# A change to a kernel

A Trainium2 kernel in Tile. Each change is traced through the code before it is run; then its result is given, and at the end why.

## The inputs

From the reference program:

~~~python
D_MODEL = 1024
BATCH = 1
SEQ = 256
DEPTH = 2
GRID_W = 64
CTX_LEN = 256
BRANCH_W = 512
N_BRANCH = 3
ML_HEADS = 4
ML_DH = 128
ML_W = ML_HEADS * ML_DH
ML_CHUNK = 64
ML_CONV = 3
DF_HEADS = 4
DF_DQK = 64
DF_DV = 128
DF_W = DF_HEADS * DF_DV
DF_QBLOCK = 128
ROPE_BASE = 10000.0
NA_HEADS = 8
NA_DH = 64
NA_W = NA_HEADS * NA_DH
NA_KH = 8
NA_KW = 16
NA_KBW = 2 * NA_KW
D_FF = 2816
EPS = 1e-6
IN_SIZES = (ML_W, ML_W, ML_W, ML_W, 4 * ML_HEADS,
            2 * DF_HEADS * DF_DQK, 2 * DF_HEADS * DF_DQK, DF_W,
            NA_W, NA_W, NA_W,
            N_BRANCH * D_MODEL)
D_IN = sum(IN_SIZES)
kernel_name = "hybrid_mlstm_diffattn_natten_macaron_dit"
_drawn_inputs = setup_inputs
def setup_inputs(seed: int = 0) -> dict:
    key = jax.random.key(seed)
    ks = jax.random.split(key, 24)
    D = D_MODEL
    def nrm(k, shape, s):
        return jax.random.normal(k, shape, jnp.float32) * s
    ib = nrm(ks[12], (DEPTH, 2, 1, ML_HEADS), 0.1)
    fb = 3.0 + 3.0 * jax.random.uniform(ks[13], (DEPTH, 2, 1, ML_HEADS), jnp.float32)
    return {
        'x': nrm(ks[0], (BATCH, SEQ, D), 1.0),
        'c': nrm(ks[1], (BATCH, D), 1.0),
        'ctx': nrm(ks[2], (BATCH, CTX_LEN, D), 1.0),
        'c_ctx': nrm(ks[3], (D,), 1.0),
        'w_ada': nrm(ks[4], (DEPTH, D, 9 * D), D ** -0.5),
        'b_ada': nrm(ks[5], (DEPTH, 9 * D), 0.02),
        'norm_g': 1.0 + nrm(ks[6], (DEPTH, 3, D), 0.05),
        'ffn_w1': nrm(ks[7], (DEPTH, 2, D, 2 * D_FF), D ** -0.5),
        'ffn_w2': nrm(ks[8], (DEPTH, 2, D_FF, D), D_FF ** -0.5),
        'w_in': nrm(ks[9], (DEPTH, D, D_IN), D ** -0.5),
        'ml_conv_w': nrm(ks[10], (DEPTH, ML_CONV, 2 * ML_W), ML_CONV ** -0.5),
        'ml_conv_b': nrm(ks[11], (DEPTH, 2 * ML_W), 0.02),
        'ml_gate_b': jnp.concatenate([ib, fb], axis=2).reshape(DEPTH, 4 * ML_HEADS),
        'ml_norm_g': 1.0 + nrm(ks[14], (DEPTH, ML_W), 0.05),
        'df_lambda': nrm(ks[15], (DEPTH, 4, DF_DQK), 0.1),
        'df_norm_g': 1.0 + nrm(ks[16], (DEPTH, DF_W), 0.05),
        'na_rel_bias': nrm(ks[17], (DEPTH, NA_HEADS, 2 * NA_KH - 1, 2 * NA_KW - 1), 0.1),
        'w_branch': nrm(ks[18], (DEPTH, N_BRANCH, BRANCH_W, D), BRANCH_W ** -0.5),
        'w_out': nrm(ks[19], (DEPTH, D, D), D ** -0.5),
        'final_g': 1.0 + nrm(ks[20], (D,), 0.05),
    }
def setup_inputs(seed=0):
    import zlib
    import numpy as np
    out = dict(_drawn_inputs(seed))
    spreads = {}
    factors = {'ml_conv_b': 8.0,
     'ml_norm_g': 4.601,
     'df_lambda': 8.0,
     'df_norm_g': 3.489,
     'na_rel_bias': 8.0}
    for name, (base, spread) in spreads.items():
        noise = np.random.default_rng([zlib.crc32(name.encode()), seed]).standard_normal(out[name].shape)
        drawn = base * np.exp(spread * noise) if base else spread * noise
        out[name] = __import__('jax').numpy.asarray(drawn.astype(out[name].dtype))
    for name, factor in factors.items():
        out[name] = (out[name] * factor).astype(out[name].dtype)
    return out
~~~

## The kernel

This version passes the check below. Parts that the changes do not touch are left out, as marked.

~~~python
import math
from contextlib import ExitStack, nullcontext
import numpy as np
import concourse.bass as bass
import concourse.tile as tile
from concourse import mybir
from concourse._compat import with_exitstack
F32 = mybir.dt.float32
F32R = mybir.dt.float32r
AF = mybir.ActivationFunctionType
ALU = mybir.AluOpType
AX = mybir.AxisListType
P = 128
D = 1024
KC = D // P
L = 2
FF = 2816
NF = FF // P
NCTX = 256
NLAT = 256
T = NCTX + NLAT
NT = T // P
EPS = 1e-6
HML = 4
HDF = 4
HNA = 8
SLICES = (slice(0, NCTX), slice(NCTX, T))
W2CUT = (0, 8, 15, 22)
TILE_G = 52
MASKED = -1.0e30
UB = 3
TB = 18
AHEAD = 400
AHEAD_A = 150
class Beside:
    def __init__(self):
        self.now, self.timed, self.count = [], [], 0
    def add(self, gen, steps, ticks):
        self.now.append([gen, steps / max(ticks, 1), 0.0])
    def at(self, gen, ticks):
        self.timed.append([gen, [self.count + t for t in ticks]])
    def tick(self):
        self.count += 1
        for e in list(self.timed):
            while e[1] and e[1][0] <= self.count:
                e[1].pop(0)
                next(e[0], None)
            if not e[1]:
                self.timed.remove(e)
        for e in list(self.now):
            e[2] += e[1]
            while e[2] >= 1.0:
                e[2] -= 1.0
                if next(e[0], "end") == "end":
                    self.now.remove(e)
                    break
    def drain(self, gen=None):
        for e in self.now + self.timed:
            if gen is None or e[0] is gen:
                for _ in e[0]:
                    pass
                (self.now if e in self.now else self.timed).remove(e)
@with_exitstack
def tile_backbone(ctx: ExitStack, tc: tile.TileContext, I, out: bass.AP):
    nc = tc.nc
    mm = nc.tensor.matmul
    ctx.enter_context(tc.manual_schedule(engines={mybir.EngineType.PE}))
    cp = ctx.enter_context(tc.tile_pool(name="cp", bufs=1))
    wp = ctx.enter_context(tc.tile_pool(name="wp", bufs=3))
    hp = ctx.enter_context(tc.tile_pool(name="hp", bufs=1))
    np_ = ctx.enter_context(tc.tile_pool(name="np", bufs=2))
    ps = ctx.enter_context(tc.tile_pool(name="ps", bufs=8, space=bass.MemoryType.PSUM))
    beside = Beside()
    tick = beside.tick
    def psum():
        return ps.tile([P, 512], F32, tag="p", name="p")
    def const(name, shape, eng=None):
        t = cp.tile(shape, F32, name="c_" + name)
        (eng or nc.scalar).dma_start(out=t, in_=I[name])
        return t
    cT = const("cT", [P, KC, 2])
    b_ada = const("b_ada", [P, L, 9, KC])
    norm_g = const("norm_g", [P, L, 3, KC])
    ident = const("ident", [P, P])
    x = cp.tile([P, KC, T], F32, name="x")
    for dt in range(KC):
        nc.scalar.dma_start(out=x[:, dt, :], in_=I["xT"][:, dt, :])
    ones = cp.tile([P, P], F32, name="ones")
    nc.gpsimd.memset(ones, 1.0)
    half = cp.tile([P, 8], F32, name="half")
    nc.gpsimd.memset(half, -0.5)
    modT = [cp.tile([P, 9, 2, KC], F32, name=f"modT{l}") for l in range(L)]
    amod = [cp.tile([P, 3, 2, KC], F32, name=f"amod{l}") for l in range(L)]
    gmod = [cp.tile([P, 3, 2, KC], F32, name=f"gmod{l}") for l in range(L)]
    sc = cp.tile([P, KC, 32], F32, name="sc")
    nc.gpsimd.memset(sc, 0.0)
    pick = cp.tile([P, 2, 32], F32, name="pick")
    nc.gpsimd.memset(pick, 0.0)
    for t in range(2):
        nc.gpsimd.memset(pick[:, t, t:t + 1], 1.0)
    th = cp.tile([P, KC, 2], F32, name="cth")
    nc.scalar.activation(th, cT, AF.Tanh, scale=0.5)
    nc.vector.scalar_tensor_tensor(th, th, 1.0, cT, ALU.add, ALU.mult)
    nc.vector.tensor_scalar_mul(sc[:, :, 0:2], th, 0.5)
    def ada_rows(l, mod, kc):
        raw = wp.tile([P, 1024], F32, tag="raw", name="raw", bufs=4)
        nc.sync.dma_start(out=raw, in_=I["w_ada"][l, kc * P:(kc + 1) * P, mod * D:(mod + 1) * D])
        return raw
    def ada_first(l, mod):
        pa = psum()
        for kc in range(KC):
            raw = ada_rows(l, mod, kc)
            for j in range(4):
                mm(pa[32 * j:32 * j + 32, 0:256], sc[:, kc, :], raw[:, j * 256:(j + 1) * 256],
                   start=kc == 0, stop=kc == KC - 1)
            yield
        yield from ada_end(l, mod, pa)
    def ada(l, mods, pool):
        for mod in mods:
            acc = [pool.tile([P, 1024], F32, tag=tag, name="acc") for tag in ("whi", "wlo")]
            for kc in range(KC):
                raw = ada_rows(l, mod, kc)
                for t in range(2):
                    if kc == 0:
                        nc.vector.tensor_scalar_mul(acc[t], raw, sc[:, kc, t:t + 1])
                    else:
                        nc.vector.scalar_tensor_tensor(acc[t], raw, sc[:, kc, t:t + 1], acc[t], ALU.mult, ALU.add)
                yield
            yield
            pa = psum()
            for t in range(2):
                for j in range(4):
                    mm(pa[32 * j:32 * j + 32, 0:256], pick[:, t, :], acc[t][:, j * 256:(j + 1) * 256],
                       start=t == 0, stop=t == 1)
            yield from ada_end(l, mod, pa)
    def ada_end(l, mod, pa):
        rows = np_.tile([P, 256], F32, tag="rows", name="rows", bufs=1)
        nc.scalar.copy(rows, pa[:, 0:256])
        yield
        pt = psum()
        for q in range(2):
            nc.tensor.transpose(pt[:, q * P:(q + 1) * P], rows[:, q * P:(q + 1) * P], ident)
        v = pt[:, 0:256].rearrange("p (q j c) -> p j q c", q=2, j=4)
        for cls in range(2):
            nc.vector.tensor_tensor(
                modT[l][:, mod, cls, :].rearrange("p (j q) -> p j q", j=4), v[:, :, :, cls],
                b_ada[:, l, mod, :].rearrange("p (j q) -> p j q", j=4), ALU.add)
        which, what = divmod(mod, 3)
        if what == 1:
            for cls in range(2):
                nc.vector.scalar_tensor_tensor(amod[l][:, which, cls, :], modT[l][:, mod, cls, :], 1.0,
                                               norm_g[:, l, which, :], ALU.add, ALU.mult)
        elif what == 2:
            nc.vector.tensor_scalar_mul(gmod[l][:, which], modT[l][:, mod], 0.5 if which == 1 else 0.25)
    def split(hi, lo, src):
        nc.scalar.copy(hi, src)
        nc.vector.tensor_sub(lo, src, hi.bitcast(F32))
    def weights(src, n=1024, extra=None, soon=False):
        raw = wp.tile([P, 1024], F32, tag="raw", name="raw", bufs=4)
        nc.sync.dma_start(out=raw[:, :n], in_=src)
        hi = (extra or wp).tile([P, 1024], F32R, tag="whi", name="whi")
        lo = (extra or wp).tile([P, 1024], F32R, tag="wlo", name="wlo")
        with tc.high_priority(offset=AHEAD) if soon else nullcontext():
            split(hi[:, :n], lo[:, :n], raw[:, :n])
        return hi, lo
    def three(dst, w, wat, a, aat, start, stop):
        mm(dst, w[0][:, wat], a[1][:, aat[0], aat[1]], start=start, stop=False)
        mm(dst, w[0][:, wat], a[0][:, aat[0], aat[1]], start=False, stop=False)
        mm(dst, w[1][:, wat], a[0][:, aat[0], aat[1]], start=False, stop=stop)
    def dense(pt, w, k0, a, at, first, last, n=KC):
        for k in range(n):
            three(pt[:, at], w, slice(k * P, (k + 1) * P), a, (k0 + k, at), first and k == 0, last and k == n - 1)
            tick()
    def split_pair(name):
        return (hp.tile([P, KC, T], F32R, tag="hhi", name="hhi"),
                hp.tile([P, KC, T], F32R, tag="hlo", name="hlo"))
    ssq = cp.tile([P, T], F32, name="ssq")
    def square_sum(dt, cs):
        if dt == 0:
            nc.scalar.activation(ssq[:, cs], x[:, dt, cs], AF.Square)
            return
        sq = np_.tile([P, 256], F32, tag="sq", name="sq", bufs=2)
        nc.scalar.activation(sq, x[:, dt, cs], AF.Square)
        nc.vector.tensor_tensor(ssq[:, cs], ssq[:, cs], sq, ALU.add)
    def rstd_rows(cs):
        n = (cs.stop - cs.start) // P
        p1 = psum()
        for t in range(n):
            mm(p1[:, t:t + 1], ssq[:, cs.start + t * P:cs.start + (t + 1) * P], ones[:, 0:1], start=True, stop=True)
        r = np_.tile([P, 4], F32, tag="r", name="r")
        dg = np_.tile([P, 2, P], F32, tag="dg", name="dg", bufs=1)
        with tc.high_priority(offset=AHEAD):
            nc.vector.tensor_scalar(r[:, :n], p1[:, :n], 1.0 / D, EPS, ALU.mult, ALU.add)
            nc.gpsimd.tensor_tensor(r[:, :n], r[:, :n], half[:, :n], ALU.pow)
            for t in range(n):
                nc.vector.tensor_scalar_mul(dg[:, t, :], ident, r[:, t:t + 1])
        yield
        p2 = psum()
        for t in range(n):
            mm(p2[:, t * P:(t + 1) * P], ones, dg[:, t, :], start=True, stop=True)
        yield p2
    def norm_mod(l, which, h, cls, scaled=None):
        cs = SLICES[cls]
        rows = rstd_rows(cs)
        yield next(rows)
        rb = next(rows)
        yield
        us = []
        def scale(kc):
            u = scaled[:, kc, cs] if scaled else np_.tile([P, 256], F32, tag="u", name="u", bufs=UB)
            nc.vector.scalar_tensor_tensor(u, x[:, kc, cs], amod[l][:, which, cls, kc:kc + 1], rb[:, 0:256],
                                           ALU.mult, ALU.mult)
            us.append(u)
        if scaled:
            for kc in range(KC):
                scale(kc)
            yield
        for kc in range(KC):
            if not scaled:
                scale(kc)
            shift = modT[l][:, 3 * which, cls, kc:kc + 1]
            nc.scalar.activation(h[0][:, kc, cs], us[kc], AF.Identity, bias=shift)
            nc.vector.scalar_tensor_tensor(h[1][:, kc, cs], us[kc], shift, h[0][:, kc, cs].bitcast(F32),
                                           ALU.add, ALU.subtract)
        yield
    def residual(l, which, dt, pt, cls, nxt):
        cs = SLICES[cls]
        with tc.high_priority(offset=AHEAD) if dt >= KC - 2 else nullcontext():
            nc.vector.scalar_tensor_tensor(x[:, dt, cs], pt[:, cs], gmod[l][:, which, cls, dt:dt + 1],
                                           x[:, dt, cs], ALU.mult, ALU.add)
            if nxt:
                square_sum(dt, cs)
    def norm_begin(l, which, h, before):
        if before is None:
            with tc.tile_pool(name="first", bufs=1) as fp:
                scaled = fp.tile([P, KC, T], F32, name="scaled")
                g, g1 = (norm_mod(l, which, h, c, scaled) for c in (0, 1))
                vec = ada_first(l, 3 * which)
                for f in (g, g1, vec, vec, vec, vec, g, g1, g, g1):
                    next(f)
                for _ in vec:
                    pass
                next(g)
                next(g1)
            return g1
        g, g1 = norm_mod(l, which, h, 0), norm_mod(l, which, h, 1)
        beside.at(g, (5, 12, 12, 12))
        for k in range(3):
            before(k)
        beside.drain(g)
        return g1
    stack = {}
    def open_pool(name):
        e = stack["pool"] = ExitStack()
        return e.enter_context(tc.tile_pool(name=name, bufs=1, reuse_waits="tile"))
    def close_pool():
        stack.pop("pool").close()
    late = {}
    def load_late():
        if late:
            return
        def load(name, shape):
            t = late[name] = cp.tile(shape, F32, name="c_" + name)
            tc.keep_in_program_order(nc.sync.dma_start(out=t, in_=I[name]))
            return t
        nsel0 = load("nsel", [P, 64])
        for name, shape in (("tri", [P, 2, P]), ("cosT", [P, 256]), ("sinT", [P, 256]), ("nmask", [P, 64]),
                            ("final_g", [P, KC])):
            load(name, shape)
        nsel = late["nselr"] = cp.tile([P, 64], F32R, name="nselr")
        nc.vector.tensor_copy(nsel, nsel0)
        nlam = late["nlam"] = cp.tile([P, L], F32, name="nlam")
        lv = wp.tile([P, 1024], F32, tag="raw", name="lv", bufs=4)[:, 0:L * 256].rearrange(
            "p (l v d) -> p l v d", l=L, v=4)
        tc.keep_in_program_order(
            nc.sync.dma_start(out=lv, in_=I["df_lam"].unsqueeze(0).to_broadcast([P, L, 4, 64])))
        nc.vector.tensor_tensor(lv[:, :, 0::2, :], lv[:, :, 0::2, :], lv[:, :, 1::2, :], ALU.mult)
        ls = cp.tile([P, L, 2], F32, name="ls")
        nc.vector.tensor_reduce(out=ls, in_=lv[:, :, 0::2, :], axis=AX.X, op=ALU.add)
        nc.scalar.activation(ls, ls, AF.Exp)
        for l in range(L):
            li = 0.8 - 0.6 * math.exp(-0.3 * l)
            nc.vector.tensor_sub(nlam[:, l:l + 1], ls[:, l, 1:2], ls[:, l, 0:1])
            nc.vector.tensor_scalar_add(nlam[:, l:l + 1], nlam[:, l:l + 1], -li)
    def ada_all(vectors, pool):
        for l, m in vectors:
            yield from ada(l, (m,), pool)
    def ffn(l, i, classes, out_classes_next, before, vectors):
        which = 2 * i
        cs = slice(SLICES[classes[0]].start, SLICES[classes[-1]].stop)
        both = len(classes) == 2
        h = split_pair("h")
        w1 = I["w1"][l, i]
        w2 = I["w2"][l, i]
        gen = None
        if both:
            gen = norm_begin(l, which, h, before)
        else:
            for _ in norm_mod(l, which, h, classes[0]):
                pass
        pool = open_pool(f"ff{l}{i}")
        ghi = pool.tile([P, NF, T], F32R, name="ghi")
        glo = pool.tile([P, NF, T], F32R, name="glo")
        def act(j, pa, pb):
            g = pool.tile([P, T], F32, tag="g", name="g", bufs=1)[:, cs]
            nc.scalar.activation(g, pa[:, cs], AF.Tanh, scale=0.5)
            nc.vector.scalar_tensor_tensor(g, g, 1.0, pa[:, cs], ALU.add, ALU.mult)
            nc.vector.tensor_tensor(g, g, pb[:, cs], ALU.mult)
            split(ghi[:, j, cs], glo[:, j, cs], g)
        def w1_unit(k, **kw):
            return weights(w1[k], **kw)
        if both:
            ws = [w1_unit(k, extra=pool if k == 3 else None, soon=k < 2) for k in range(4)]
            pts = [psum() for _ in range(4)]
            beside.at(gen, (5, 12, 12, 12))
            for cls in (0, 1):
                if cls:
                    beside.drain(gen)
                at = SLICES[cls]
                for k in (0, 2):
                    for kc in range(KC):
                        for n in (k, k + 1):
                            three(pts[n][:, at], ws[n], slice(kc * P, (kc + 1) * P), h, (kc, at), kc == 0, kc == KC - 1)
                            tick()
                    if cls == 1:
                        act(k // 2, pts[k], pts[k + 1])
        load_late()
        beside.add(ada_all(vectors, pool), 10 * len(vectors), 480 if both else 300)
        for j in range(2 if both else 0, NF):
            pts = []
            for k in (2 * j, 2 * j + 1):
                w = w1_unit(k)
                pts.append(psum())
                dense(pts[-1], w, 0, h, cs, True, True)
            act(j, *pts)
        g = (ghi, glo)
        cuts = list(zip(W2CUT, W2CUT[1:]))
        def unit(dt, u, extra=None):
            a, b = cuts[u]
            return weights(w2[dt][:, a * P:b * P], (b - a) * P, extra)
        def run(pt, w, u, at):
            a, b = cuts[u]
            dense(pt, w, a, g, at, a == 0, b == NF, b - a)
        def whole(dt):
            pt = psum()
            for u in range(len(cuts)):
                run(pt, unit(dt, u), u, cs)
            for cls in classes:
                residual(l, which, dt, pt, cls, cls in out_classes_next)
        if not both:
            for dt in range(KC):
                whole(dt)
            beside.drain()
            close_pool()
            return None
        for dt in range(KC - 2):
            whole(dt)
        beside.drain()
        p6, p6t, p7 = psum(), psum(), psum()
        for u in range(2):
            w = unit(6, u)
            run(p6, w, u, SLICES[0])
            run(p6t, w, u, SLICES[1])
        w6 = unit(6, 2, pool)
        c, t = SLICES
        run(p6, w6, 2, c)
        residual(l, which, 6, p6, 0, 0 in out_classes_next)
        w7 = [unit(7, u) for u in range(3)]
        for u in range(3):
            run(p7, w7[u], u, c)
        residual(l, which, 7, p7, 0, 0 in out_classes_next)
        def end(k):
            run(p7, w7[k], k, t)
            if k == 2:
                residual(l, which, 7, p7, 1, 1 in out_classes_next)
                run(p6t, w6, 2, t)
                residual(l, which, 6, p6t, 1, 1 in out_classes_next)
                close_pool()
        return end
    def mixers(l, before):
        full = l < L - 1
        c0 = 0 if full else NCTX
# ... lines 383 to 393 left out
        def small(shape, tag, bufs=2):
            return mp.tile(shape, F32, tag=tag, name=tag, bufs=bufs)
        def t2k(name):
            return mp.tile([P, T], F32, tag="t2k", name=name, bufs=TB)
        def loaded(name, shape, src):
            t = mp.tile(shape, F32, name=name)
            nc.scalar.dma_start(out=t, in_=src)
            return t
# ... lines 402 to 406 left out
        def proj(tile_i, cs):
            w = weights(wf[tile_i])
            pt = psum()
            dense(pt, w, 0, h, cs, True, True)
            return pt
        def v_part(pts, w, u, ts):
            for k2 in range(2):
                kc = 2 * u + k2
                wat = slice(k2 * 512, (k2 + 1) * 512)
                for t in ts:
                    at = slice(t * P, (t + 1) * P)
                    mm(pts[t], h[0][:, kc, at], w[1][:, wat], start=kc == 0, stop=False)
                    mm(pts[t], h[0][:, kc, at], w[0][:, wat], start=False, stop=False)
                    mm(pts[t], h[1][:, kc, at], w[0][:, wat], start=False, stop=kc == KC - 1)
                    tick()
        def proj_v(vi):
            pts = [psum() for _ in range(NT)]
            for u in range(4):
                v_part(pts, weights(wv[vi, u]), u, range(NT))
            return pts
        def v_tile(name, ones_too=False):
            v = mp.tile([P, NT, HML, 132], F32, tag="v", name=name, bufs=2)
            if ones_too:
                nc.gpsimd.memset(v[:, :, :, 128:132], 1.0)
            return v
        def pow_rstd(ss, n):
            nc.vector.tensor_scalar(ss, ss, 1.0 / n, EPS, ALU.mult, ALU.add)
            nc.gpsimd.tensor_tensor(ss, ss, half[:, 0:4], ALU.pow)
        def transposed(tiles):
            pt = psum()
            for k, a in enumerate(tiles):
                nc.tensor.transpose(pt[:, k * P:(k + 1) * P], a, ident)
            return pt
        def later(gen, n):
            for _ in range(n):
                yield
            yield from gen
        def spread(products, aux=None, steps=1, ticks=1):
            if aux:
                beside.add(aux, steps, ticks)
            for f in products:
                f()
            if aux:
                beside.drain(aux)
        ysum = mp.tile([P, KC, T], F32, name="ysum")
        def gate(i, dt, tag="tg"):
            pg = proj(28 + i * KC + dt, qc)
            t = t2k("tg2") if tag == "t2k" else mp.tile([P, T], F32, tag="tg", name="tg", bufs=2)
            nc.scalar.activation(t[:, qc], pg[:, qc], AF.Tanh, scale=0.5)
            return t
        def branch(i, d2, oT, tgs, y=None):
            w = weights(I["wb"][l, i, d2])
            for k2 in range(2):
# ... lines 460 to 470 left out
                if y:
                    split(y[0][:, dt, qc], y[1][:, dt, qc], ysum[:, dt, qc])
        def merge(i, d2, oT, between=None):
            tgs = [gate(i, 2 * d2 + k2) for k2 in range(2)]
            if between:
                between()
            branch(i, d2, oT[0], tgs)
        def out_pair():
            return (mp.tile([P, 4, T], F32R, tag="ohi", name="ohi", bufs=1),
                    mp.tile([P, 4, T], F32R, tag="olo", name="olo", bufs=1))
# ... lines 481 to 497 left out
        for t, pt in enumerate(pv1):
# ... lines 499 to 505 left out
        def rev(a):
            return a.rearrange("p (s t) -> p s t", s=2)[:, :, ::-1]
        def fwd(a):
            return a.rearrange("p (s t) -> p s t", s=2)
# ... lines 510 to 514 left out
        def scan(a, op):
            b = t2k("scan")
            d = 1
            while d < T:
                nc.vector.tensor_copy(b[0:64, 0:d], a[0:64, 0:d])
                nc.vector.tensor_tensor(b[0:64, d:T], a[0:64, d:T], a[0:64, 0:T - d], op)
                a, b = b, (a if d > 1 else t2k("scan2"))
                d *= 2
            return a
# ... lines 524 to 531 left out
        mt2 = mp.tile([P, T], F32R, name="mt2")
# ... lines 533 to 540 left out
        ztT = mp.tile([P, NT, 4, HML], F32, name="ztT")
        em = mp.tile([P, NT, 2, HML], F32, name="em")
        def gates_done():
            pz = transposed([zt[:, t * P:(t + 1) * P] for t in range(NT)])
            nc.vector.tensor_copy(ztT, pz.rearrange("p (t g c) -> p t g c", t=NT, g=4)[:, :, :, 0:HML])
            nc.scalar.activation(em, ztT[:, :, 2:4, :], AF.Exp, scale=-1.0)
# ... lines 547 to 563 left out
        def ml_qk(hd):
            qk[hd] = (conv_silu(proj(hd, qc), hd, qc), conv_silu(proj(4 + hd, allc), 4 + hd, allc))
# ... lines 566 to 570 left out
        hs = {b: mp.tile([P, HML, P], F32, tag="hs", name="hs", bufs=4) for b in qts}
        hss = {b: mp.tile([P, 4], F32, tag="hss", name="hss", bufs=4) for b in qts}
        qscale = 0.25 * 128 ** -0.5
        def in_runs(bs):
            runs = []
            for b in bs:
                if runs and runs[-1][1] == b:
                    runs[-1][1] = b + 1
                else:
                    runs.append([b, b + 1])
            return [slice(b0 * P, b1 * P) for b0, b1 in runs]
# ... lines 582 to 635 left out
        def normed(hs, hss):
            for b in qts:
                pow_rstd(hss[b], P)
                nc.vector.tensor_tensor(hs[b], hs[b], hss[b].unsqueeze(2).to_broadcast([P, HML, P]), ALU.mult)
        def ml_out(oT):
            tos = []
            for hd in range(HML):
                po = proj(8 + hd, qc)
                to = t2k("to")
                nc.scalar.activation(to[:, qc], po[:, qc], AF.Tanh, scale=0.5)
                tos.append(to)
            for hd, to in enumerate(tos):
                pt = transposed([hs[b][:, hd, :] for b in qts])
                v = t2k("ov")[:, qc]
                nc.vector.tensor_scalar_mul(v, pt[:, 0:nq], mg[:, hd:hd + 1])
                nc.vector.scalar_tensor_tensor(v, to[:, qc], 1.0, v, ALU.add, ALU.mult)
                split(oT[0][:, hd, qc], oT[1][:, hd, qc], v)
        def t2r(name):
            return mp.tile([P, T], F32R, tag="t2k", name=name, bufs=TB)
        def halves(pt, cs, key):
            two = [t2r("st") for _ in range(2)]
            rest = t2r("rest") if key else None
            for j, t in enumerate(two):
                own, other = slice(64 * j, 64 * j + 64), slice(64 - 64 * j, 128 - 64 * j)
                nc.scalar.copy(t[own, cs], pt[own, cs])
                if key:
                    nc.scalar.copy(t[other, cs], pt[own, cs])
                nc.vector.tensor_sub((rest[own, cs] if key else t[other, cs]), pt[own, cs], t[own, cs].bitcast(F32))
            return two + [rest] if key else two
        def qk_scores(pS, q, k, j, bb, nk):
            own = slice(64 * j, 64 * j + 64)
            mm(pS[:, 0:nk], q[j][own, bb], k[2][own, 0:nk], start=True, stop=False)
            mm(pS[:, 0:nk], q[j][:, bb], k[j][:, 0:nk], start=False, stop=True)
        def rope(pt):
            lat = SLICES[1]
            t = mp.tile([P, 256], F32, tag="rt", name="rt", bufs=1)
            for g in range(4):
                nc.scalar.copy(t[32 * g:32 * g + 32], pt[32 * (g ^ 1):32 * (g ^ 1) + 32, lat])
            nc.vector.tensor_tensor(t, t, sinT, ALU.mult)
            nc.vector.tensor_tensor(pt[:, lat], pt[:, lat], cosT, ALU.mult)
            nc.vector.tensor_tensor(pt[:, lat], pt[:, lat], t, ALU.add)
        def df_qk(hd):
            got = []
            for ti, cs in ((12 + hd, qc), (16 + hd, allc)):
                pt = proj(ti, cs)
                rope(pt)
                got.append(halves(pt, cs, ti >= 16))
            qk[hd] = got
        ds, dss = {}, {}
        def piped(stages, items):
            state = {}
            for step in range(len(items) + len(stages) - 1):
                for s, f in enumerate(stages):
                    n = step - s
                    if 0 <= n < len(items):
                        with tc.high_priority(offset=AHEAD_A):
                            state[n] = f(items[n], state.get(n))
                        yield
        def df_head(hd):
            q, k = qk.pop(hd)
            def scores(b, _):
                bb = slice(b * P, (b + 1) * P)
                nk = T if b >= 2 else NCTX
                es = []
                mx = small([P, 2], "dmx", 4)
                sm = small([P, 2], "dsm", 4)
                pSs = [psum(), psum()]
                for j in range(2):
                    qk_scores(pSs[j], q, k, j, bb, nk)
                for j, pS in enumerate(pSs):
                    nc.vector.reduce_max(out=mx[:, j:j + 1], in_=pS[:, 0:nk], axis=AX.X)
                    nc.vector.tensor_scalar_mul(mx[:, j:j + 1], mx[:, j:j + 1], -0.125)
                    e = t2k("de")
                    nc.scalar.activation(e[:, 0:nk], pS[:, 0:nk], AF.Exp, bias=mx[:, j:j + 1], scale=0.125,
                                         accum_out=sm[:, j:j + 1])
                    es.append(e)
                nc.vector.reciprocal(sm, sm)
                nc.vector.tensor_tensor(sm[:, 1:2], sm[:, 1:2], nlam[:, l:l + 1], ALU.mult)
                nc.vector.tensor_scalar_mul(es[0][:, 0:nk], es[0][:, 0:nk], sm[:, 0:1])
                nc.vector.scalar_tensor_tensor(es[0][:, 0:nk], es[1][:, 0:nk], sm[:, 1:2], es[0][:, 0:nk],
                                               ALU.mult, ALU.add)
                return es
            def turned(b, es):
                nk = T if b >= 2 else NCTX
                p, pT = es
                pt = transposed([p[:, a * P:(a + 1) * P] for a in range(nk // P)])
                nc.scalar.copy(pT[:, 0:nk], pt[:, 0:nk])
                return pT
            def read(b, pT):
                nk = T if b >= 2 else NCTX
                po = psum()
                for a in range(nk // P):
                    mm(po[:, 0:P], pT[:, a * P:(a + 1) * P], vdv[:, a, hd * P:(hd + 1) * P],
                       start=a == 0, stop=a == nk // P - 1)
                junk = small([P, P], "junk", 1)
                nc.scalar.activation(junk, po[:, 0:P], AF.Square, accum_out=dss[b][:, hd:hd + 1])
                nc.vector.tensor_copy(ds[b][:, hd, :], po[:, 0:P])
            return piped((scores, turned, read), list(qts))
        def df_out(oT):
            for hd in range(HDF):
                pt = transposed([ds[b][:, hd, :] for b in qts])
                nc.scalar.mul(oT[0][:, hd, qc], pt[:, 0:nq], dfg[:, hd:hd + 1])
                nc.vector.scalar_tensor_tensor(oT[1][:, hd, qc], pt[:, 0:nq], dfg[:, hd:hd + 1],
                                               oT[0][:, hd, qc].bitcast(F32), ALU.mult, ALU.subtract)
        relb = I["relb"]
        def na_bias(b, hp2):
# ... lines 742 to 753 left out
        def na_qk(hp2):
            got = []
            for ti, cs in ((20 + hp2, qc), (24 + hp2, allc)):
                got.append(halves(proj(ti, cs), cs, ti >= 24))
            qk[hp2] = got
# ... lines 759 to 782 left out
            def turned(b, es):
                nk = T if b >= 2 else NCTX
                got = []
                for e in es:
                    pt = transposed([e[:, a * P:(a + 1) * P] for a in range(nk // P)])
                    pT = t2k("nT")
                    nc.scalar.copy(pT[:, 0:nk], pt[:, 0:nk])
                    got.append(pT)
                return got
            def read(b, pTs):
                nk = T if b >= 2 else NCTX
                po = psum()
                for j, pT in enumerate(pTs):
                    hd = 2 * hp2 + j
                    for a in range(nk // P):
                        mm(po[:, 64 * j:64 * j + 64], pT[:, a * P:(a + 1) * P], vnv[:, a, hd * 64:(hd + 1) * 64],
                           start=a == 0, stop=a == nk // P - 1)
                two = slice(2 * hp2, 2 * hp2 + 2)
                nc.vector.tensor_tensor(ns[b][:, two, :], po[:, 0:128].rearrange("p (h d) -> p h d", h=2),
                                        nsum[b][:, two].unsqueeze(2).to_broadcast([P, 2, 64]), ALU.mult)
            return piped((scores, turned, read), list(qts))
        def na_out(oT):
            for k in range(4):
                pt = transposed([ns[b][:, 2 * k:2 * k + 2, :].rearrange("p h d -> p (h d)") for b in qts])
                nc.scalar.copy(oT[0][:, k, qc], pt[:, 0:nq])
                nc.vector.tensor_sub(oT[1][:, k, qc], pt[:, 0:nq], oT[0][:, k, qc].bitcast(F32))
        def do(f, *a):
            return lambda: f(*a)
# ... lines 811 to 814 left out
        for t, pt in enumerate(proj_v(1)):
# ... lines 816 to 822 left out
        for b in qts:
            ds[b] = mp.tile([P, HML, P], F32, tag="hs", name="ds", bufs=4)
            dss[b] = mp.tile([P, 4], F32, tag="hss", name="dss", bufs=4)
# ... lines 826 to 829 left out
        def na_v():
            for t, pt in enumerate(proj_v(2)):
                nc.scalar.copy(vnv[:, t, 0:512], pt)
        spread([do(merge, 0, 3, oT), na_v], df_head(3), 3 * nb, 50)
        normed(ds, dss)
# ... lines 835 to 837 left out
        for b in qts:
            ns[b] = mp.tile([P, HNA, 64], F32, tag="hs", name="ns", bufs=4)
# ... lines 840 to 842 left out
        tgs = []
        spread([do(merge, 1, 3, oT)] + [lambda dt=dt: tgs.append(gate(2, dt, "t2k")) for dt in range(6)],
               na_pair(3), 3 * nb, 60)
        tgs.append(gate(2, 6, "t2k"))
        oT = [out_pair()]
        na_out(oT[0])
        tgs.append(gate(2, 7, "t2k"))
        y = split_pair("y")
        for d2 in range(4):
            branch(2, d2, oT[0], tgs[2 * d2:2 * d2 + 2], y)
        beside.drain()
        def out_tile(dt, pt, w, at):
            dense(pt, w, 0, y, at, True, True)
        for dt in range(KC - 3 if full else KC):
            pt = psum()
            out_tile(dt, pt, weights(I["wo"][l, dt]), qc)
            for cls in (0, 1) if full else (1,):
                residual(l, 1, dt, pt, cls, True)
        if not full:
            close_pool()
            return None
        rest = []
        for dt in range(KC - 3, KC):
            rest.append((dt, psum(), weights(I["wo"][l, dt])))
            out_tile(*rest[-1], SLICES[0])
            residual(l, 1, dt, rest[-1][1], 0, True)
        def end(k):
            dt, pt, w = rest[k]
            out_tile(dt, pt, w, SLICES[1])
            residual(l, 1, dt, pt, 1, True)
            if k == 2:
                close_pool()
        return end
    for _ in ada_first(0, 1):
        pass
    for dt in range(KC):
        for cls in (0, 1):
            square_sum(dt, SLICES[cls])
    end = None
    for l in range(L):
        last = l == L - 1
        end = ffn(l, 0, (0, 1), (0, 1), end, [(l, m) for m in ((3, 4, 5, 6, 7, 8) if last else (2, 3, 4, 5, 6, 7))])
        end = mixers(l, end)
        end = ffn(l, 1, (1,) if last else (0, 1), (0, 1), end,
                  [] if last else [(l, 8), (l + 1, 0), (l + 1, 1), (l + 1, 2)])
    rows = rstd_rows(SLICES[1])
    next(rows)
    rb = next(rows)
    for kc in range(KC):
        o = x[:, kc, SLICES[1]]
        nc.vector.scalar_tensor_tensor(o, o, late["final_g"][:, kc:kc + 1], rb[:, 0:256], ALU.mult, ALU.mult)
        (nc.scalar if kc % 2 else nc.sync).dma_start(out=out[kc * P:(kc + 1) * P, :], in_=o)
def _rope():
    t = np.arange(NLAT)
    row = (t // 64).astype(np.float32)
    col = (t % 64).astype(np.float32)
    fr = (np.float32(10000.0) ** (-np.arange(0, 32, 2, dtype=np.float32) / np.float32(32))).astype(np.float32)
    ang = np.concatenate([row[:, None] * fr, col[:, None] * fr], axis=-1).astype(np.float32)
    return np.cos(ang).T.astype(np.float32), np.sin(ang).T.astype(np.float32)
def _constants():
    eye = np.eye(P, dtype=np.float32)
    s = np.arange(P)
    tri = np.zeros((P, 2, P), np.float32)
    tri[:, 0, :] = np.where(s[:, None] <= s[None, :], 0.0, MASKED)
    tri[:, 1, :] = np.where(s[:, None] >= s[None, :], 0.0, MASKED)
    cos, sin = _rope()
    cosT = np.tile(cos, (4, 1))
    sinT = np.concatenate([-sin, sin, -sin, sin], axis=0)
    nsel = np.concatenate([-np.eye(64, dtype=np.float32)] * 2, axis=0)
    c = np.arange(64)
    lo = np.clip(c - 8, 0, 48)
    ok = (c[None, :] >= lo[:, None]) & (c[None, :] < lo[:, None] + 16)
    nmask = np.tile(np.where(ok, 0.0, MASKED).astype(np.float32), (2, 1))
    return dict(ident=eye, nsel=nsel, tri=tri, cosT=cosT, sinT=np.ascontiguousarray(sinT), nmask=nmask)
def _layout(i):
    a = {k: np.asarray(v) for k, v in i.items()}
    o = {}
    def cols(v, *lead):
        return np.ascontiguousarray(np.moveaxis(v.reshape(*v.shape[:-1], -1, P), -1, 0))
    o["xT"] = np.ascontiguousarray(
        np.concatenate([a["ctx"][0], a["x"][0]], 0).T.reshape(KC, P, T).transpose(1, 0, 2))
    o["cT"] = np.ascontiguousarray(np.stack([a["c_ctx"], a["c"][0]], -1).reshape(KC, P, 2).transpose(1, 0, 2))
    o["w_ada"] = np.ascontiguousarray(a["w_ada"])
    o["b_ada"] = cols(a["b_ada"]).reshape(P, L, 9, KC)
    o["norm_g"] = cols(a["norm_g"])
    o["final_g"] = cols(a["final_g"])
    def blocks(w, n):
        lead = w.shape[:-2]
        k = w.shape[-2] // P
        w = w.reshape(*lead, k, P, n, P)
        m = len(lead)
        return np.ascontiguousarray(np.moveaxis(w, (m + 2, m + 1, m, m + 3), (m, m + 1, m + 2, m + 3))).reshape(
            *lead, n, P, k * P)
# ... lines 936 to 946 left out
    at = 2064
# ... lines 948 to 973 left out
def kernel(**inputs):
# ... lines 975 to 978 left out
    for name, a in _layout(inputs).items():
        arrays[f"in_{name}"] = a
        aps[name] = nc.dram_tensor(f"in_{name}", a.shape, mybir.dt.from_np(a.dtype), kind="ExternalInput").ap()
    out = nc.dram_tensor("out_0", (D, NLAT), F32, kind="ExternalOutput").ap()
# ... lines 983 to 987 left out
~~~

## The check

Each version is built for the chip and then run in the instruction-level simulator with its race detector on. The run must end, and the outputs must be finite and agree with the reference within bounds. A version can fail by a data race, a semaphore race, a deadlock, NaN or inf, wrong values, a read of memory that it has not written, or a refusal by the build. The simulator fills memory that was never written with NaN and refuses most reads of bytes that still belong to an earlier tile. Tile gives a tile its slot at its first write; tiles of one tag take their slots in the order in which the code first writes them, while other ready work may be reordered; a deadlock over slots is found when the kernel is built.

## Change 1, to the kernel above

~~~diff
--- before.py
+++ after.py
@@ -31,7 +31,8 @@
 UB = 3
 TB = 18
 AHEAD = 400
-AHEAD_A = 150
+FIRST = 6
+COLD = ((8, 10, 12, 14, 16, 17), (16, 18, 20, 22, 23, 24))
 class Beside:
     def __init__(self):
         self.now, self.timed, self.count = [], [], 0
@@ -60,6 +61,19 @@
                 for _ in e[0]:
                     pass
                 (self.now if e in self.now else self.timed).remove(e)
+class Joined:
+    def __init__(self, pool, n, m):
+        self.pool, self.n, self.m = pool, n, m
+        self.a, self.b = pool.tile([P, m, T], F32R, name="head"), None
+    def before(self, dtype, shape):
+        return self.pool.tile(shape, dtype, tag="tail", name="room", bufs=1)
+    def __getitem__(self, key):
+        p, k, t = key
+        if k < self.m:
+            return self.a[p, k, t]
+        if self.b is None:
+            self.b = self.pool.tile([P, self.n - self.m, T], F32R, tag="tail", name="tail", bufs=1)
+        return self.b[p, k - self.m, t]
 @with_exitstack
 def tile_backbone(ctx: ExitStack, tc: tile.TileContext, I, out: bass.AP):
     nc = tc.nc
@@ -78,13 +92,13 @@
         t = cp.tile(shape, F32, name="c_" + name)
         (eng or nc.scalar).dma_start(out=t, in_=I[name])
         return t
-    cT = const("cT", [P, KC, 2])
-    b_ada = const("b_ada", [P, L, 9, KC])
-    norm_g = const("norm_g", [P, L, 3, KC])
-    ident = const("ident", [P, P])
+    cT = const("cT", [P, KC, 2], nc.sync)
     x = cp.tile([P, KC, T], F32, name="x")
     for dt in range(KC):
-        nc.scalar.dma_start(out=x[:, dt, :], in_=I["xT"][:, dt, :])
+        nc.sync.dma_start(out=x[:, dt, :], in_=I["xT"][:, dt, :])
+    b_ada = const("b_ada", [P, L, 9, KC], nc.gpsimd)
+    norm_g = const("norm_g", [P, L, 3, KC], nc.gpsimd)
+    ident = const("ident", [P, P], nc.gpsimd)
     ones = cp.tile([P, P], F32, name="ones")
     nc.gpsimd.memset(ones, 1.0)
     half = cp.tile([P, 8], F32, name="half")
@@ -106,15 +120,33 @@
         raw = wp.tile([P, 1024], F32, tag="raw", name="raw", bufs=4)
         nc.sync.dma_start(out=raw, in_=I["w_ada"][l, kc * P:(kc + 1) * P, mod * D:(mod + 1) * D])
         return raw
-    def ada_first(l, mod):
+    def ada_first(l, mod, part, room):
         pa = psum()
-        for kc in range(KC):
-            raw = ada_rows(l, mod, kc)
-            for j in range(4):
-                mm(pa[32 * j:32 * j + 32, 0:256], sc[:, kc, :], raw[:, j * 256:(j + 1) * 256],
-                   start=kc == 0, stop=kc == KC - 1)
+        c0 = mod * D + part * 512
+        for k2 in range(KC // 2):
+            raw = room[:, k2, :]
+            nc.sync.dma_start(out=raw.rearrange("p (k c) -> p k c", k=2),
+                              in_=I["w_ada"][l, k2 * 256:(k2 + 1) * 256, c0:c0 + 512].rearrange("(k p) c -> p k c", k=2))
+            for k in range(2):
+                kc = 2 * k2 + k
+                for j in range(4):
+                    mm(pa[32 * j:32 * j + 32, 0:P], sc[:, kc, :], raw[:, k * 512 + j * P:k * 512 + (j + 1) * P],
+                       start=kc == 0, stop=kc == KC - 1)
             yield
-        yield from ada_end(l, mod, pa)
+        rows = np_.tile([P, 256], F32, tag="rows", name="rows", bufs=1)[:, 0:P]
+        with tc.high_priority(offset=AHEAD):
+            nc.scalar.copy(rows, pa[:, 0:P])
+        yield
+        pt = psum()
+        nc.tensor.transpose(pt[:, 0:P], rows, ident)
+        ks = slice(4 * part, 4 * part + 4)
+        v = pt[:, 0:P].rearrange("p (j c) -> p j c", j=4)
+        with tc.high_priority(offset=AHEAD):
+            for cls in range(2):
+                nc.vector.tensor_tensor(modT[l][:, mod, cls, ks], v[:, :, cls], b_ada[:, l, mod, ks], ALU.add)
+                if mod % 3 == 1:
+                    nc.vector.scalar_tensor_tensor(amod[l][:, mod // 3, cls, ks], modT[l][:, mod, cls, ks], 1.0,
+                                                   norm_g[:, l, mod // 3, ks], ALU.add, ALU.mult)
     def ada(l, mods, pool):
         for mod in mods:
             acc = [pool.tile([P, 1024], F32, tag=tag, name="acc") for tag in ("whi", "wlo")]
@@ -155,11 +187,10 @@
     def split(hi, lo, src):
         nc.scalar.copy(hi, src)
         nc.vector.tensor_sub(lo, src, hi.bitcast(F32))
-    def weights(src, n=1024, extra=None, soon=False):
+    def weights(src, n=1024, extra=None, soon=False, room=None):
         raw = wp.tile([P, 1024], F32, tag="raw", name="raw", bufs=4)
         nc.sync.dma_start(out=raw[:, :n], in_=src)
-        hi = (extra or wp).tile([P, 1024], F32R, tag="whi", name="whi")
-        lo = (extra or wp).tile([P, 1024], F32R, tag="wlo", name="wlo")
+        hi, lo = room or ((extra or wp).tile([P, 1024], F32R, tag=tag, name=tag) for tag in ("whi", "wlo"))
         with tc.high_priority(offset=AHEAD) if soon else nullcontext():
             split(hi[:, :n], lo[:, :n], raw[:, :n])
         return hi, lo
@@ -199,29 +230,22 @@
         for t in range(n):
             mm(p2[:, t * P:(t + 1) * P], ones, dg[:, t, :], start=True, stop=True)
         yield p2
-    def norm_mod(l, which, h, cls, scaled=None):
+    def norm_part(l, which, h, kc, cls, rb):
+        cs = SLICES[cls]
+        u = np_.tile([P, 256], F32, tag="u", name="u", bufs=UB)
+        nc.vector.scalar_tensor_tensor(u, x[:, kc, cs], amod[l][:, which, cls, kc:kc + 1], rb, ALU.mult, ALU.mult)
+        shift = modT[l][:, 3 * which, cls, kc:kc + 1]
+        nc.scalar.activation(h[0][:, kc, cs], u, AF.Identity, bias=shift)
+        nc.vector.scalar_tensor_tensor(h[1][:, kc, cs], u, shift, h[0][:, kc, cs].bitcast(F32),
+                                       ALU.add, ALU.subtract)
+    def norm_mod(l, which, h, cls):
         cs = SLICES[cls]
         rows = rstd_rows(cs)
         yield next(rows)
         rb = next(rows)
         yield
-        us = []
-        def scale(kc):
-            u = scaled[:, kc, cs] if scaled else np_.tile([P, 256], F32, tag="u", name="u", bufs=UB)
-            nc.vector.scalar_tensor_tensor(u, x[:, kc, cs], amod[l][:, which, cls, kc:kc + 1], rb[:, 0:256],
-                                           ALU.mult, ALU.mult)
-            us.append(u)
-        if scaled:
-            for kc in range(KC):
-                scale(kc)
-            yield
         for kc in range(KC):
-            if not scaled:
-                scale(kc)
-            shift = modT[l][:, 3 * which, cls, kc:kc + 1]
-            nc.scalar.activation(h[0][:, kc, cs], us[kc], AF.Identity, bias=shift)
-            nc.vector.scalar_tensor_tensor(h[1][:, kc, cs], us[kc], shift, h[0][:, kc, cs].bitcast(F32),
-                                           ALU.add, ALU.subtract)
+            norm_part(l, which, h, kc, cls, rb[:, 0:256])
         yield
     def residual(l, which, dt, pt, cls, nxt):
         cs = SLICES[cls]
@@ -231,18 +255,6 @@
             if nxt:
                 square_sum(dt, cs)
     def norm_begin(l, which, h, before):
-        if before is None:
-            with tc.tile_pool(name="first", bufs=1) as fp:
-                scaled = fp.tile([P, KC, T], F32, name="scaled")
-                g, g1 = (norm_mod(l, which, h, c, scaled) for c in (0, 1))
-                vec = ada_first(l, 3 * which)
-                for f in (g, g1, vec, vec, vec, vec, g, g1, g, g1):
-                    next(f)
-                for _ in vec:
-                    pass
-                next(g)
-                next(g1)
-            return g1
         g, g1 = norm_mod(l, which, h, 0), norm_mod(l, which, h, 1)
         beside.at(g, (5, 12, 12, 12))
         for k in range(3):
@@ -293,14 +305,15 @@
         w1 = I["w1"][l, i]
         w2 = I["w2"][l, i]
         gen = None
-        if both:
+        cold = both and not before
+        if both and before:
             gen = norm_begin(l, which, h, before)
-        else:
+        elif not both:
             for _ in norm_mod(l, which, h, classes[0]):
                 pass
         pool = open_pool(f"ff{l}{i}")
         ghi = pool.tile([P, NF, T], F32R, name="ghi")
-        glo = pool.tile([P, NF, T], F32R, name="glo")
+        glo = Joined(pool, NF, 6) if cold else pool.tile([P, NF, T], F32R, name="glo")
         def act(j, pa, pb):
             g = pool.tile([P, T], F32, tag="g", name="g", bufs=1)[:, cs]
             nc.scalar.activation(g, pa[:, cs], AF.Tanh, scale=0.5)
@@ -309,7 +322,49 @@
             split(ghi[:, j, cs], glo[:, j, cs], g)
         def w1_unit(k, **kw):
             return weights(w1[k], **kw)
-        if both:
+        def cold_start(n):
+            rooms = glo.before(F32, [P, KC, 1024])
+            scale, shift = ([ada_first(l, 3 * which + what, part, rooms[:, 4 * (1 - what):4 * (1 - what) + 4, :])
+                             for part in (0, 1)] for what in (1, 0))
+            for dt in range(KC):
+                for at in SLICES:
+                    square_sum(dt, at)
+            rows = [rstd_rows(at) for at in SLICES]
+            next(scale[0])
+            for r in rows:
+                next(r)
+            rb = []
+            for r in rows:
+                next(scale[0])
+                rb.append(next(r)[:, 0:256])
+            for g in (scale[0], shift[0]):
+                for _ in g:
+                    pass
+            ws = []
+            for k in range(n):
+                at = 6 + 4 * k
+                room = [ghi[:, a:a + 2, :].rearrange("p a t -> p (a t)") for a in (at, at + 2)] if k < 4 else None
+                ws.append(w1_unit(k, room=room, soon=k < 2))
+            pts = [psum() for _ in range(n)]
+            beside.at(scale[1], COLD[0])
+            beside.at(shift[1], COLD[1])
+            for part, order in enumerate(((0, 2, 4), (4, 0, 2))):
+                if part:
+                    beside.drain()
+                for kc in range(4 * part, 4 * part + 4):
+                    for cls in (0, 1):
+                        norm_part(l, which, h, kc, cls, rb[cls])
+                for k in order:
+                    for kc in range(4 * part, 4 * part + 4):
+                        for j in (k, k + 1):
+                            three(pts[j], ws[j], slice(kc * P, (kc + 1) * P), h, (kc, slice(0, T)),
+                                  kc == 0, kc == KC - 1)
+                            tick()
+                    if part:
+                        act(k // 2, pts[k], pts[k + 1])
+        if cold:
+            cold_start(FIRST)
+        elif both:
             ws = [w1_unit(k, extra=pool if k == 3 else None, soon=k < 2) for k in range(4)]
             pts = [psum() for _ in range(4)]
             beside.at(gen, (5, 12, 12, 12))
@@ -326,7 +381,7 @@
                         act(k // 2, pts[k], pts[k + 1])
         load_late()
         beside.add(ada_all(vectors, pool), 10 * len(vectors), 480 if both else 300)
-        for j in range(2 if both else 0, NF):
+        for j in range(FIRST // 2 if cold else 2 if both else 0, NF):
             pts = []
             for k in (2 * j, 2 * j + 1):
                 w = w1_unit(k)
@@ -688,7 +743,7 @@
                 for s, f in enumerate(stages):
                     n = step - s
                     if 0 <= n < len(items):
-                        with tc.high_priority(offset=AHEAD_A):
+                        with tc.high_priority(offset=150):
                             state[n] = f(items[n], state.get(n))
                         yield
         def df_head(hd):
@@ -873,11 +928,6 @@
             if k == 2:
                 close_pool()
         return end
-    for _ in ada_first(0, 1):
-        pass
-    for dt in range(KC):
-        for cls in (0, 1):
-            square_sum(dt, SLICES[cls])
     end = None
     for l in range(L):
         last = l == L - 1
~~~

### Trace

1. The hunks, in order.
- Constants: `AHEAD_A` goes; `FIRST = 6` and the tick lists `COLD` come in.
- `Joined`: `glo` becomes a `head` of 6 columns plus a lazily made `tail` of 16; tag "tail" (bufs=1) is shared with `room`.
- Constant loads move to the sync and gpsimd queues; fp32 to fp32, no cast.
- `ada_first`: one 512-column part per call, staged in `room`; PSUM tiles `pa`, `pt`; writes `modT`, `amod` at `ks`.
- `weights`: optional `room` for hi/lo.
- `norm_part` is split out; `scaled` and the "first" pool go.
- `ffn`: `cold_start(6)` for l=0, i=0; six "p" tiles; `ghi` columns as weight room; the j loop starts at 3.
- `offset=150` is the old value inlined.
- The top-level `ada_first` and `square_sum` move into `cold_start`.

2. SBUF. `room` is 8·1024·4 = 32768 bytes, `tail` 16·512·4 = 32768, `head` 6·2048 = 12288. The sum 45056 equals the old `glo`, 22·2048. With `extra=None` in the cold path, units 4 and 5 take two of the three wp "whi"/"wlo" slots. No growth.

3. Arithmetic of `ada_first`. The DMA source `(k p) c -> p k c` puts row 256·k2+128·k+p on partition p, so `kc = 2 * k2 + k` matches `sc[:, kc, :]`. The destination splits only the free axis. `pa[32j+c, f]` holds column c0+128j+f; after the transpose `pt[f, 32j+c]`, and `v[:, j, cls]` is chunk 4·part+j, which is `ks`. Each j is its own quadrant and `start=kc == 0` opens each. All 128 rows of `pa[:, 0:P]` are written, since `sc` has 32 columns. The indices agree.

4. Sharing of `rooms`. `scale` (what=1, mod 1) uses rows 0:4, `shift` (what=0, mod 0) rows 4:8. Part 1 reloads the rows that part 0 read; the accesses are to one tile and its history orders them. The last reads of `room` are the matmuls of `shift[1]` at tick 22. `tail` is first written by `act(6, ...)`, far later, so the one slot is free. `act(0..2)` use `head`, k < 6.

5. `ghi` as room. k=0..3 give `at` = 6, 10, 14, 18, covering columns 6:22, 1024 elements each for hi and lo. The cold `act` calls write columns 2, 0, 1. Column 6 is overwritten at j=6, after all cold matmuls. No overlap in time.

6. Who writes `modT`/`amod` before `norm_part`? Part 0 reads kc 0..3, written by `scale[0]` and `shift[0]`, both run to the end first. `scale[0]` has five yields; three `next` calls precede the `for`. Part 1 reads kc 4..7 after `beside.drain()`. Six ticks per list cover five yields and the final section; part 0 has 3·4·2 = 24 ticks, and the last entry is 24. `ssq` is written by `square_sum` before `rstd_rows`.

7. PSUM slots: tag "p", `bufs=8`, one bank a tile. First writes in code order before the dense loop: `pa`(scale0), `p1`(0), `p1`(1), `p2`(0), `p2`(1), `pt`, `pa`(shift0), `pt`. All but the two `p2` are released by short reads. When do the `p2` go? `rb.append(next(r)[:, 0:256])` are views of them, and `norm_part(..., rb[cls])` reads them for kc 4..7 in part 1. Both stay live through the whole of part 0. In the old code the `scaled` path read `rb` for all kc at once and released it.

8. Part 0 by ticks, `order` (0, 2, 4), eight ticks per k.
- Ticks 1, 2: `pts[0]`, `pts[1]` written. Live: 2 + 2 = 4.
- Tick 8: `pa`(scale1) written: 5.
- Ticks 9, 10: `pts[2]`, `pts[3]`: 7.
- Ticks 10, 12, 14: remaining matmuls of scale1.
- Tick 16: `beside.timed` holds scale first, so `nc.scalar.copy(rows, pa[:, 0:P])` is traced, then `pa`(shift1) gets its first matmul: it takes the eighth slot; once the copy ends, scale1's slot frees: 7.
- Before tick 17: `pts[4]` written: 8 (two `p2`, five `pts`, `pa`(shift1)).
- Tick 17: `nc.tensor.transpose(pt[:, 0:P], rows, ident)` of scale1 needs a ninth slot.

9. Can any of the eight be released before that transpose? 
- `p2`(0), `p2`(1): their last readers are `norm_part` for kc 4..7, which read `amod[l][:, which, cls, kc:kc + 1]`, written from this same `pt`. They depend on the transpose.
- `pts[0..4]`: released by `act`, after `kc == KC - 1`, which needs `h[:, 7]` from those same `norm_part` calls.
- `pa`(shift1): released by its `nc.scalar.copy(rows, ...)` at tick 23, after its matmuls at ticks 18, 20, 22.

10. Could those shift1 matmuls run ahead of the stalled transpose as other ready work? They need no new slot, so suppose they do. The copy still writes a new tile `np_.tile([P, 256], F32, tag="rows", name="rows", bufs=1)`. The single "rows" slot holds scale1's `rows`, written at tick 16, whose only reader is the stalled transpose. So the copy has no slot, and `pa`(shift1) is never released. Independently, `tc.manual_schedule(engines={mybir.EngineType.PE})` is in force for PE.

11. Could the order of first writes differ? `pa`(shift1) at tick 16 and `pts[4]` both precede `pt`(scale1) in code order, and all carry tag "p", so they take their slots first. The cycle is: transpose needs a "p" slot; the only slot not behind the transpose's result belongs to `pa`(shift1); its release needs the "rows" slot; that slot needs the transpose.

12. A second count, without the "rows" link. After tick 17, `pts[5]` is written: two `p2` plus six `pts` are eight tiles. `pt`(shift1) at tick 24 then needs a ninth, and all eight wait on `modT[l][:, 0, cls, 4:8]`, which comes from that `pt`: the `pts` through `h`, and `p2` at least through the three "u" slots (`UB = 3`), each held until its `shift` is read, so only three of the eight scale operations could run. With `pa`(shift1) live as well, `pts[5]` itself is already the ninth tile. The shortage holds either way.

13. Remaining places. `three(pts[j], ...)` writes 512 fp32 columns, one bank, `start` at kc 0, one group per bank. The j loop from `FIRST // 2` = 3 continues after acts 0..2. `dense(pt, w, a, g, ...)` indexes `glo[:, k, at]` with integer k, which `Joined.__getitem__` serves. The vector adds take one PSUM input each. The first call in `mixers` to `norm_begin` is left out; `ffn(l, 0)` returns `end`, so `before` is not None there.

14. Weighing. Values, indices, SBUF space and the reuse of `room` and `ghi` close. The PSUM count does not: eight banks are held when scale1's `pt` needs one at tick 17, and none can be released without it, on every schedule. Slots are assigned at build, so the forecast is a deadlock over the "p" slots reported when the kernel is built, before any simulation.

Verdict before the run: it deadlocks (chance of passing: 4 in 100).

### Result

The version deadlocked.

~~~text
DeadlockException: Deadlock detected!
Tile p_440 (needed by I-441, InstMatmult from kernel.py::141) is waiting for a slot of tag 'p' (without tag= or offset=, a tile's tag is its name) of pool 'ps' (bufs=8); all of that tag's slots are held by p_199, p_211, p_302, p_303, p_304, p_305, p_306, p_427.
Tile whi_686 (needed by I-688, InstTensorCopy from kernel.py::188) is waiting for a slot of tag 'whi' (without tag= or offset=, a tile's tag is its name) of pool 'wp' (bufs=3); all of that tag's slots are held by whi_292, whi_298, whi_649.
Tile raw_832 (needed by I-833, InstDMACopy from kernel.py::121) is waiting for a slot of tag 'raw' (without tag= or offset=, a tile's tag is its name) of pool 'wp' (bufs=4); all of that tag's slots are held by raw_684, raw_725, raw_760, raw_801.
If the tiles on a line above must be live at the same time, raise bufs= for their tag or give some of them another tag.
  line 1033, in kernel: with tile.TileContext(nc) as tc:
~~~

## Trying a fix

Step 8 found it: p_199 and p_211 are the two `p2`, p_302 to p_306 are `pts[0..4]`, p_427 is `pa`(shift1), and p_440 is scale1's `pt`. The "whi" and "raw" lines follow from it. `rb` must leave PSUM early, which also answers step 12.

~~~diff
--- before.py
+++ after.py
@@ -335,7 +335,10 @@
                 next(r)
             rb = []
-            for r in rows:
+            keep = pool.tile([P, T], F32, tag="g", name="keep", bufs=1)
+            for at, r in zip(SLICES, rows):
                 next(scale[0])
-                rb.append(next(r)[:, 0:256])
+                with tc.high_priority(offset=AHEAD):
+                    nc.vector.tensor_copy(keep[:, at], next(r)[:, 0:256])
+                rb.append(keep[:, at])
             for g in (scale[0], shift[0]):
                 for _ in g:
~~~

The copies release both `p2`. At tick 17 five `pts`, `pa`(shift1) and `pt`(scale1) make seven, `pts[5]` the eighth; at tick 24 six `pts` and `pt`(shift1) fit once `pa` is copied. `keep` shares the "g" slot, so SBUF does not grow, and its last read in part 1 precedes every `act`. The fp32 copy keeps the values. The remaining risk is a fault that the deadlock hid, in the `room` or `ghi` reuse; a pass is likely. Chance of passing: 85 in 100.

The patched version passed the check.

The patched version passed in the simulator and was not run on a chip. It confirms that freeing both `p2` early suffices. The patch leaves the slots of "whi" and "raw" as they were, so those two waits followed from the wait on "p". The patch cures the fault and gives up no part of the change; it adds two vector copies. `keep` holds "g" until the part 1 reads, on which every `act` depends anyway. Putting both `p2` in one bank would free one slot, which by the same count is enough, but it was not run.

## Why change 1 failed

The rule comes from the code and the message: tag "p" has `bufs=8`, and a tile holds its slot from first write to last access, read or write. `yield p2` also stands in the earlier passing kernel, where the `scaled` path traced all reads of `rb` before any `pts` matmul, and none of those reads waited on a later "p" tile.

On a chip. The build stops while the instructions are being ordered, so no program exists and nothing reaches a chip.

The trace in hindsight. Steps 7, 8 and 9 decide the case, and they hold. The message shows no wait on "rows", so the link in steps 10 and 11 is unconfirmed: the `pa` of `shift[1]` was likely held by `tc.manual_schedule` on PE, which step 10 named without stating its effect.

The second shortage, in step 12, was not reached. The patched version lacks it: at tick 24 six `pts` and `pt` need seven slots, and the `pa` and `pt` tiles before them are released by reads that do not need that `pt`. Its pass supports steps 2 to 6 on `rooms`, `ghi` and the indices, though no run tested those hunks alone. Step 13 rested on the left-out call in `mixers` and said so.

To carry over. When a change keeps a view of a PSUM tile for a later phase or opens more accumulators at once, count the live tiles of that tag at each first write against `bufs`. At a full count, check whether any holder can be released before the waiting tile is written. A holder cannot be if its last read needs that tile's result, or needs work that must stay behind that tile's first write in program order.
